# A change to a kernel

A Trainium2 kernel in raw Bass. Each change is traced through the code before it is run; then its result is given, and at the end why.

## The inputs

From the reference program:

~~~python
D_MODEL = 1024
BATCH = 1
SEQ = 256
DEPTH = 2
CHUNK = 64
MEM_LEN = 256
Q_BLOCK = 128
N_MIXERS = 2
DA_HEADS = 6
DA_HEAD_DIM = 64
DA_WIDTH = DA_HEADS * 2 * DA_HEAD_DIM
HG_HEADS = 6
HG_KEY_DIM = 128
HG_VAL_DIM = 128
HG_KEY_WIDTH = HG_HEADS * HG_KEY_DIM
HG_VAL_WIDTH = HG_HEADS * HG_VAL_DIM
MEM_HEADS = 4
MEM_HEAD_DIM = 64
MEM_WIDTH = MEM_HEADS * MEM_HEAD_DIM
MIX_WIDTH = DA_WIDTH + MEM_WIDTH
D_FF_DENSE = 2816
N_EXPERTS = 8
TOP_K = 2
D_FF_EXPERT = 3584
EPS = 1e-6
MASK_VALUE = -1e30
N_A = (DEPTH + 1) // 2
N_B = DEPTH // 2
F32 = jnp.float32
RET_HEADS = 4
RET_DK = 256
RET_DV = 512
RET_CHUNK = 128
MLA_HEADS = 8
MLA_NOPE = 128
MLA_ROPE = 64
MLA_V = 128
MLA_Q_RANK = 256
MLA_KV_RANK = 256
ATTN_Q_BLOCK = 128
MOBA_HEADS = 16
MOBA_DH = D_MODEL // MOBA_HEADS
MOBA_BLOCK = 256
MOBA_TOPK = 3
MOBA_Q_CHUNK = 32
ROPE_THETA = 10000.0
LN_EPS = 1e-5
RMS_EPS = 1e-6
NEG = -1e30
DN_ALPHA = (2.0 * DEPTH) ** 0.25
DN_BETA = (8.0 * DEPTH) ** -0.25
N_ODD = DEPTH // 2
def setup_inputs(seed=0):
    out = dict(first_inputs(seed))
    for name, value in second_inputs(seed + 1).items():
        if name != "x":
            out[name + "_2"] = value
    for name, value in third_inputs(seed + 2).items():
        if name != "x":
            out[name + "_3"] = value
    return out
def setup_inputs(seed=0):
    import zlib
    import numpy as np
    out = dict(_drawn_inputs(seed))
    spreads = {}
    factors = {'a_mem_norm': 8.0,
     'b_out_norm': 3.324,
     'b_mem_norm': 8.0,
     'q_norm_even_2': 8.0,
     'kv_norm_even_2': 8.0,
     'norm_post_3': 2.958,
     'mlstm_conv_b_3': 2.692}
    for name, (base, spread) in spreads.items():
        noise = np.random.default_rng([zlib.crc32(name.encode()), seed]).standard_normal(out[name].shape)
        drawn = base * np.exp(spread * noise) if base else spread * noise
        out[name] = __import__('jax').numpy.asarray(drawn.astype(out[name].dtype))
    for name, factor in factors.items():
        out[name] = (out[name] * factor).astype(out[name].dtype)
    return out
~~~

## The kernel

This version passes the check below. Parts that the changes do not touch are left out, as marked.

~~~python
from contextlib import ExitStack, contextmanager
import numpy as np
import concourse.bass as bass
from concourse import mybir
F32 = mybir.dt.float32
F32R = mybir.dt.float32r
I32 = mybir.dt.int32
U32 = mybir.dt.uint32
ACT = mybir.ActivationFunctionType
ALU = mybir.AluOpType
AX_X = mybir.AxisListType.X
ds = bass.ds
P = 128
S = 256
TT = S // P
D = 1024
DC = D // P
SLOTS = 3
SLOT = 4096
STAGE_SEMS = (range(148, 190), range(190, 232))
NEG = -1e30
def alibi_slopes(n):
    return 2.0 ** (-8.0 * np.arange(1, n + 1) / n)
def constant_arrays():
# ... lines 25 to 31 left out
    causal = np.where(t[None, :] <= t[:, None], 0.0, NEG)
# ... lines 33 to 43 left out
    for half in (64, 32, 16, 8, 4, 2, 1):
# ... lines 45 to 55 left out
    half = np.zeros((P, P))
# ... lines 57 to 64 left out
    c["freq"] = np.stack([np.repeat(ret[:64], 2), np.repeat(ret[64:], 2), np.tile(ang, 4)], 1)
# ... lines 66 to 68 left out
    c["experts"] = np.tile(np.arange(8.0), (P, 1))
# ... lines 70 to 98 left out
        self.eng, self.sem, self.n = eng, sem, 0
# ... lines 100 to 106 left out
    def sem(self, name):
        s = self.stack.enter_context(self.nc.semaphore(name, num=self.sems[self.n]))
        self.n += 1
        return s
# ... lines 111 to 127 left out
    half = nk // 2
# ... lines 129 to 139 left out
    r.acc, r.n, r.tiles, r.rows, r.loads, r.bias = acc, n, tiles, rows, loads or whole, bias
# ... lines 141 to 154 left out
def grouped_loads(w, nk, outer, inner, pick):
    def loads(p):
# ... lines 157 to 165 left out
class Stream:
# ... lines 167 to 194 left out
        m.slot = (r.first + j) % SLOTS
# ... lines 196 to 198 left out
        m.bank, m.before = group % SLOTS, i + group // SLOTS
        m.halves = i * (per * r.parts) + (r.halves + j * r.parts)
# ... lines 201 to 204 left out
    def load(self, sp, r, i, j):
        m = self.place(r, i, j)
        if nonzero(m.uses):
            sp.wait_ge(self.k.panel_used, m.number - (SLOTS - 1))
        for dst, src in (r.loads(m.p) if r.kind != "experts" else r.expert_loads(i + j // r.per_turn, j % r.per_turn)):
            sp.dma_start(dst(self.k.ring[:, m.slot, :]), src).then_inc(self.k.panel_loaded[m.slot], 16)
    def load_range(self, sp, a, b):
        while a < b:
            r, p = self.flat[a]
            n = min(r.count - p, b - a)
            trips = n // r.per_turn if n >= 2 * r.per_turn and a >= SLOTS else 0
            if trips:
                with sp.Fori(0, trips) as i:
                    for j in range(r.per_turn):
                        self.load(sp, r, i, p + j)
            for m in range(trips * r.per_turn, n):
                self.load(sp, r, 0, p + m)
            a += n
    def ahead(self, sp):
        i = self.at
        nxt = self.starts[i + 1] if i + 1 < len(self.starts) else len(self.flat)
        end = min(nxt + SLOTS, len(self.flat))
# ... lines 227 to 229 left out
        self.load_range(sp, self.starts[i] + SLOTS, end)
    def round_weights(self, act, m, halves=(0, 1)):
        k = self.k
        for h in halves[0:m.r.parts]:
            if h == 0:
                act.wait_ge(k.panel_loaded[m.slot], m.landed)
# ... lines 236 to 238 left out
            elif h == 0:
                if nonzero(m.panels_before):
                    act.wait_ge(k.panel_used, m.panels_before)
            elif nonzero(m.number):
                act.wait_ge(k.panel_used, m.number)
            b = (m.buffer + h) % 2
            src = m.r.part_view(k.ring[:, m.slot, :], m.j, h)
            k.nc.scalar.activation(self.part(k.w_hi, b, m), src, ACT.Copy).then_inc(k.hi_ready, 1)
    def rest_of_weights(self, dve, m, halves=(0, 1)):
        k = self.k
        for h in halves[0:m.r.parts]:
            dve.wait_ge(k.hi_ready, m.halves + (h + 1))
            b = (m.buffer + h) % 2
            src = m.r.part_view(k.ring[:, m.slot, :], m.j, h)
# ... lines 253 to 257 left out
    def each(self, eng, r, body):
        trips = r.count // SLOTS if r.count >= 2 * SLOTS and r.acc == 1 and r.group >= SLOTS and r.parts == 2 else 0
        if trips:
            with eng.Fori(0, trips) as i:
                for j in range(SLOTS):
                    body(self.place(r, i, j))
        for p in range(trips * SLOTS, r.count):
# ... lines 265 to 273 left out
    def each_with_next(self, eng, runs, prepare, body, side, evict_first=False):
        for step in side.get(0, ()):
            step()
        self.open_stage(prepare)
        for step in side.get(1, ()):
            step()
        for n, r in enumerate(runs):
            trips = (r.count - 1) // SLOTS if r.count > 2 * SLOTS and r.acc == 1 and r.group >= SLOTS and r.parts == 2 else 0
            if side:
                trips = 0
            if trips:
                with eng.Fori(0, trips) as i:
                    for j in range(SLOTS):
                        prepare(self.place(r, i, j + 1))
                        body(self.place(r, i, j))
            for p in range(trips * SLOTS, r.count):
                if p + 1 < r.count:
                    prepare(self.place(r, 0, p + 1))
                elif n + 1 < len(runs):
                    prepare(self.place(runs[n + 1], 0, 0))
                elif not evict_first:
# ... lines 295 to 298 left out
                for step in side.get(r.first - runs[0].first + p + 2, ()):
                    step()
    def products(self, pe, m, by_chunk=False):
        k, nc, r = self.k, self.k.nc, m.r
        begins, ends = m.j % r.acc == 0, m.j % r.acc == r.acc - 1
        if not r.split:
            pe.wait_ge(k.panel_loaded[m.slot], m.landed)
# ... lines 306 to 309 left out
        for h in range(max(r.parts, 1)):
# ... lines 311 to 315 left out
            else:
                rounds = ((None, ((k.ring[:, m.slot, 0:nk * width].rearrange("p (k c) -> p k c", k=nk), src),)),)
            for o in range(width // P if kind == "F" else r.tiles):
                if r.kind == "R":
                    out = k.ps[:, 2 * m.bank, 0:S]
                elif kind == "F":
                    at = (h * (width // P) + o) * (r.n if r.acc == 1 else 512)
                    out = k.ps[:, 2 * m.bank + at // 512, at % 512:at % 512 + r.n]
                elif r.kind == "FT":
# ... lines 325 to 332 left out
                for n, c in ((n, c) for n in range(len(rounds)) for c in range(nk)):
# ... lines 334 to 341 left out
                    for i, (w, x) in enumerate(passes):
                        if r.kind == "R":
                            lhs, rhs = (k.w_hi, k.w_lo)[n][:, b, c * width:c * width + P], x[:, c, :]
                        elif kind == "F":
# ... lines 346 to 352 left out
                if r.bias is not None and closes and kind == "T":
                    row = r.bias(m.p) if r.kind == "FT" else r.bias(m.p)[:, at:at + width]
# ... lines 355 to 358 left out
    def stage(self, name, side=None, extra=(), source=(), features=None, norm=False, heads=None,
              first_turns=0, last_turns=0, spare="six"):
# ... lines 361 to 367 left out
        with stage(k, name) as st:
            extra_loaded = st.sem("extra_loaded") if extra else None
            steps = side(st) if side else {}
            if features:
                first = self.place(runs[0], 0, 0).bank
                banks = [2 * ((first + 1 + i // 2) % SLOTS) + i % 2 for i in range(4)]
                turn, high, low, self.features_split = features_of(k, st, banks, *features)
                for c in range(DC):
                    steps.setdefault("act", {}).setdefault(0, []).append(lambda c=c: high(c))
                    steps.setdefault("dve", {}).setdefault(0, []).append(lambda c=c: low(c))
# ... lines 378 to 381 left out
            if source:
                source_high = st.sem("source_high")
                self.source_split = st.sem("source_split")
                for q in range(len(source)):
                    steps.setdefault("act", {}).setdefault(q, []).append(lambda q=q: high_parts(q))
                    steps.setdefault("dve", {}).setdefault(q, []).append(lambda q=q: low_parts(q))
# ... lines 388 to 394 left out
            def low_parts(q):
                values, high, low = source[q]
                for i, at in quads(q):
                    if at.start < values.shape[1]:
                        nc.vector.wait_ge(source_high, 2 * q + i + 1)
                        nc.vector.tensor_tensor(low[:, at, :], values[:, at, :], high[:, at, :].bitcast(F32),
# ... lines 401 to 406 stand in the diff
                if extra:
                    sp.wait_ge(extra_loaded, 16 * len(extra))
                for step in steps.get("sp", ()):
                    step()
            @st.block.tensor
            def _(pe):
                beside = steps.get("pe")
                turn_identity(k, first_turns, 7)
                for step in (beside or {}).get(0, ()):
                    step()
                if features:
                    for c in range(DC):
                        turn(c)
                for r in runs:
                    if not beside and not features:
                        self.each(pe, r, lambda m: self.products(pe, m))
                        continue
                    for p in range(r.count):
                        self.products(pe, self.place(r, 0, p), by_chunk=features and r is runs[0] and p == 0)
                        if not beside:
# ... lines 427 to 433 stand in the diff
                    turn_identity(k, last_turns, 2 * next(b for b in range(SLOTS) if b not in used))
                elif last_turns:
                    panels = [(r, p) for r in runs for p in range(r.count)]
                    m = self.place(panels[-3][0], 0, panels[-3][1])
                    pe.wait_ge(k.group_read[m.bank], m.before + 1)
                    turn_identity(k, last_turns, 2 * m.bank)
            @st.block.scalar
            def _(act):
                self.each_with_next(act, runs, lambda m, halves=(0, 1): self.round_weights(act, m, halves),
                                    lambda m: evict(act, m, "act"), steps.get("act", {}))
            @st.block.vector
            def _(dve):
                self.each_with_next(dve, runs, lambda m, halves=(0, 1): self.rest_of_weights(dve, m, halves),
                                    lambda m: evict(dve, m, "dve"), steps.get("dve", {}), evict_first=norm)
            if "pool" in steps:
                @st.block.gpsimd
                def _(pool):
                    for step in steps["pool"]:
                        step()
        self.at += 1
def turn_identity(k, n, bank):
    for _ in range(n):
        k.nc.tensor.transpose(k.ps[:, bank, 0:P], k.ident[:, :], k.ident[:, :])
def to_features(dst, c0=0, func=ACT.Copy, chunks=4, bias=None, scale=1.0):
    def evict(nc, banks, p):
        flat = banks.rearrange("p b n -> p (b n)")
        if bias is None:
            return nc.scalar.activation(dst[:, ds(p * 4 + c0, chunks), :].rearrange("p c n -> p (c n)"),
                                        flat[:, 0:chunks * dst.shape[2]], func, scale=scale)
        n = dst.shape[2]
        for c in range(chunks):
            last = nc.scalar.activation(dst[:, ds(p * 4 + (c0 + c), 1), :].rearrange("p c n -> p (c n)"),
# ... lines 466 to 468 left out
def to_tokens(dst, f0=0, width=512):
    def evict(nc, banks, p):
        return nc.scalar.activation(dst[:, :, ds(p * 512 + f0, width)], banks[:, :, 0:width], ACT.Copy)
# ... lines 472 to 477 left out
def half_features(dst, func=ACT.Copy, bias=None, scale=1.0):
    def evict(nc, bank):
        if bias is None:
            return nc.scalar.activation(dst.rearrange("p c n -> p (c n)"), bank, func, scale=scale)
        for c in range(2):
            last = nc.scalar.activation(dst[:, c, :], bank[:, c * S:(c + 1) * S], func, bias=bias(c))
        return last
    return evict
def half_tokens(dst):
    def evict(nc, bank):
        return nc.scalar.activation(dst, bank.rearrange("p (t n) -> p t n", t=TT), ACT.Copy)
# ... lines 489 to 498 left out
def features_of(k, st, banks, x, out, gain=None, shift=None):
    nc = k.nc
    turned, high_ready, split = st.sem("turned"), st.sem("high_ready"), st.sem("features_split")
# ... lines 502 to 508 left out
    def turn(c):
# ... lines 510 to 515 left out
        last.then_inc(turned, 1)
    def high(c):
        if shifts_first(c):
            if c % 2:
                return
            nc.scalar.wait_ge(turned, pair(c))
# ... lines 522 to 527 left out
        nc.scalar.wait_ge(turned, pair(c))
# ... lines 529 to 549 left out
def layer_scales(k, st, halves, w_gain, w_bias, moments=True):
# ... lines 551 to 580 left out
    def roots():
# ... lines 582 to 584 left out
    return {"act": {0: [request], last_: [roots]},
            "dve": {first: [lambda: half_sums(0)], last_: [lambda: half_sums(1), normalise]}}, normed
def layer_then_rms_scales(k, st, halves, w_gain, w_bias):
    nc = k.nc
    steps, normed = layer_scales(k, st, halves, w_gain, w_bias)
    squares_summed, rms_ready, rms_scale = st.sem("squares_summed"), st.sem("rms_ready"), st.sem("rms_scale")
    run_ = k.stream.jobs[k.stream.at][0]
    bank = k.stream.place(run_, 0, halves[1]).bank
    free = [b for b in range(2 * SLOTS + 2) if b // 2 != bank][0:2 * TT]
# ... lines 594 to 617 left out
def scales_of(k, st, eps=1e-6):
# ... lines 619 to 628 left out
    def first_half():
        nc.vector.wait_ge(squares_summed, 1)
        nc.vector.tensor_scalar(k.stat[:, 4:6], k.stat[:, 0:2], 1.0 / D, eps, ALU.mult, ALU.add).then_inc(half_ready, 1)
    def roots():
# ... lines 633 to 638 left out
    def scales():
# ... lines 640 to 644 left out
    return squares, first_half, roots, scales
def residual_scales(k, st):
    squares, first_half, roots, scales = scales_of(k, st)
# ... lines 648 to 651 left out
        k.nc.scalar.wait_ge(k.group_read[m.bank], m.before + 1)
        squares(half, k.x, junk)
    return {"act": {2: [lambda: added(0)], 3: [lambda: added(1), roots]}, "dve": {2: [first_half], 3: [scales]}}
def input_scales(k, st):
# ... lines 656 to 666 stand in the diff
    return evict
def router_steps(k, st, v, x, gain_row):
    nc = k.nc
    rows_turned = st.sem("rows_turned")
    steps = scaled_tokens(k, st, x, gain_row)
# ... lines 672 to 688 left out
def normed_features(k, name, x, out, gain=None, shift=None, eps=1e-6, second=None, zeros=None):
    nc = k.nc
    with stage(k, name) as st:
# ... lines 692 to 707 left out
        def _(act):
# ... lines 709 to 715 left out
            for c in range(DC):
# ... lines 717 to 727 left out
        def _(dve):
# ... lines 729 to 740 left out
            for c in range(DC):
# ... lines 742 to 748 left out
                elif shift is None:
# ... lines 750 to 754 left out
        def _(pe):
            if gain is not None:
                pe.wait_ge(scaled, TT)
            for c in range(DC):
# ... lines 759 to 763 left out
def feature_norm(k, name, x, heads, per, out, tmp, eps, pieces, center=False, gain=None, one_gain=None, shift=None,
                 gate=None):
    nc = k.nc
    with stage(k, name) as st:
# ... lines 768 to 828 left out
        def _(dve):
            o = Order(dve, dve_order)
            def finish(p):
# ... lines 832 to 835 left out
                dst = of(out, p) if plain else of(x, p)
                if one_gain is None:
                    last = nc.vector.tensor_tensor(dst, of(x, p), spread(root(p), p), ALU.mult)
                else:
                    assert per == 1
                    h = h1 - h0
                    last = nc.vector.scalar_tensor_tensor(dst.rearrange("p h g n -> p (h g) n"),
# ... lines 843 to 872 left out
def head_steps(k, st, parts, gain, tmp, gate=None):
# ... lines 874 to 956 left out
    u.causal = causal
# ... lines 958 to 962 left out
def attention(k, name, groups, work, last_turns=0, scaled=True):
    nc = k.nc
    units = []
    for g, (us, r0, dv, dst, gate) in enumerate(groups):
# ... lines 967 to 973 left out
    with stage(k, name) as st:
# ... lines 975 to 980 left out
        def _(pe):
            for s in range(n_units + 3):
# ... lines 983 to 991 left out
                if 2 <= s <= n_units + 1:
# ... lines 993 to 999 left out
                    for b, rows, first_token, to in u.blocks:
                        for t, at, n in sorted(u.tiles):
                            if t * P < first_token:
                                continue
                            turned = k.ps[0:rows, 2 + m % 2, to + t * P - first_token:to + (t + 1) * P - first_token]
# ... lines 1005 to 1025 left out
        def _(dve):
# ... lines 1027 to 1079 left out
            def outputs(m):
                u, g, _, is_last = units[m]
                if is_last and groups[g][4] is not None:
                    _, r0, dv, dst, gate = groups[g]
# ... lines 1084 to 1094 left out
        def _(act):
            for s in range(n_units + 4):
# ... lines 1097 to 1117 left out
                if s >= 4:
                    m = s - 4
                    u, g, _, is_last = units[m]
                    if is_last and groups[g][4] is None:
                        _, r0, dv, dst, _ = groups[g]
                        act.wait_ge(values_done, m + 1)
                        nc.scalar.activation(dst, k.ps[r0:r0 + dv, 4 + g % 2, 0:S], ACT.Copy).then_inc(out_read, 1)
# ... lines 1125 to 1137 left out
        f0, half = (c - gu) * 4, rows(c) // 2
# ... lines 1139 to 1149 left out
    r.gu, r.tiles, r.experts, r.rows = gu, tiles, experts, rows
    return r
def modulation_sums(k, st, w, v):
    nc = k.nc
    loaded = [nc.alloc_semaphore(f"ada_loaded{i}") for i in range(3)]
# ... lines 1155 to 1178 left out
def swiglu(k, name, x, h_in, hidden, gated, raw, weight=None, extra=(), beside=None, features=None):
    nc, stream = k.nc, k.stream
# ... lines 1181 to 1199 left out
    with stage(k, name) as st:
# ... lines 1201 to 1205 left out
        squares, first_half, roots, scales = scales_of(k, st)
        x_added = st.sem("x_added")
        @st.block.sync
        def _(sp):
            for dst, src in extra:
                sp.dma_start(dst, src).then_inc(extra_loaded, 16)
            stream.ahead(sp)
            if extra:
                sp.wait_ge(extra_loaded, 16 * len(extra))
# ... lines 1215 to 1318 left out
TURNED_ROOM = S * 2 // (TURNED_RANK + 1)
REST = TURNED_ROOM - P
# ... lines 1321 to 1341 left out
def plan_routed(k, v):
# ... lines 1343 to 1360 left out
    half = lambda pair_: tuple(x.rearrange("p c (s n) -> p (c s) n", s=2)[:, 0:DC, :] for x in pair_)
    picked_one = (one_tile("picked_one_hi", 14336, 8), one_tile("picked_one_lo", 15360, 8))
    v.picked = {1: (half(k.h), picked_one)}
    both = pair("picked_both", 14336, 16)[:, :, 0:TURNED_ROOM]
    v.turned = (both[:, 0:DC, :], both[:, DC:2 * DC, :])
# ... lines 1366 to 1388 left out
def routed_experts(k, v, x, final_gain):
    nc, stream = k.nc, k.stream
# ... lines 1391 to 1452 left out
        before = used_before(g, h)
# ... lines 1454 to 1473 left out
    with stage(k, "experts") as st:
# ... lines 1475 to 1479 left out
        turned, slots_ready = st.sem("turned"), st.sem("slots_ready")
# ... lines 1481 to 1484 left out
        half_loaded = [[nc.alloc_semaphore(f"half_loaded{s}_{h}") for h in range(2)] for s in range(SLOTS)]
# ... lines 1486 to 1503 left out
        def _(sp):
            sp.wait_ge(order_ready, 1)
            numbers = {}
            for g, (e, c) in enumerate(order):
# ... lines 1508 to 1511 left out
                if g < SLOTS:
                    sp.wait_ge(k.panel_used, m.number - (SLOTS - 1))
                src = r.gate_up[:, ds(expert * GATE_PANELS + c, 1), :] if c < GATE_PANELS else \
                    r.down[:, ds(expert * DOWN_PANELS + (c - GATE_PANELS), 1), :]
                for h in range(2):
                    cols = slice(h * (SLOT // 2), (h + 1) * (SLOT // 2))
                    if g >= SLOTS:
                        sp.wait_ge(k.lo_ready, r.halves + 2 * (g - SLOTS) + h + 1)
                    sp.dma_start(k.ring[:, m.slot, cols].unsqueeze(1),
                                 src[:, :, cols]).then_inc(half_loaded[m.slot][h], 16)
            sp.wait_ge(picks_made, all_fills)
            sp.dma_start(k.rows[:, 0, :], final_gain).then_inc(final_loaded, 16)
            nxt = stream.starts[stream.at + 1]
            stream.load_range(sp, nxt, min(nxt + SLOTS, len(stream.flat)))
            sp.wait_ge(final_loaded, 16)
        @st.block.tensor
        def _(pe):
# ... lines 1529 to 1555 left out
            def turn_one_hot(e):
# ... lines 1557 to 1567 left out
                last.then_inc(turned, 1)
# ... lines 1569 to 1662 left out
            def down(e, c):
# ... lines 1664 to 1675 left out
                for h in range(2):
                    pe.wait_ge(k.lo_ready, r.halves + 2 * g + h + 1)
                    w_hi, w_lo = (w.rearrange("p (f n) -> p f n", f=2) for w in (high(g, h), low(g, h)))
                    for ff in range(2):
                        f = f0 + 2 * h + ff
                        for t in range(n):
                            at = slice(t * P, min((t + 1) * P, room(e)))
                            rows = at.stop - at.start
                            if turned_rank(e) and t == 1:
                                for d in range(2):
                                    cols = slice(d * 512, (d + 1) * 512)
                                    y = k.ps[:, 6 + d, :]
                                    both = lambda: nc.tensor.matmul(y[0:2 * REST, :], v.hidden_rest[:, f, :],
# ... lines 1689 to 1753 left out
        def _(act):
            def split(g, h):
                act.wait_ge(half_loaded[stream.place(r, 0, g).slot][h], 16 * (g // SLOTS + 1))
# ... lines 1757 to 1837 left out
            def turned_slots(e):
                act.wait_ge(turned, gathered(e) + 1)
# ... lines 1840 to 1919 left out
        def _(dve):
# ... lines 1921 to 2035 left out
            top = k.small[:, 0:16].rearrange("p (t e) -> p t e", t=TT)
            index = k.small_u[:, 0:16].rearrange("p (t e) -> p t e", t=TT)
            index_f = k.small[:, 16:32].rearrange("p (t e) -> p t e", t=TT)
            w = k.small[:, 32:40].rearrange("p (t e) -> p t e", t=TT)
            second = k.small[:, 40:56].rearrange("p (t e) -> p t e", t=TT)
# ... lines 2041 to 2046 left out
            for t in range(TT):
                o(nc.vector.tensor_scalar(v.chosen[:, t, :], k.experts, index_f[:, t, 0:1], None, ALU.is_equal))
                o(nc.vector.tensor_scalar(second[:, t, :], k.experts, index_f[:, t, 1:2], None, ALU.is_equal))
            nc.vector.tensor_tensor(v.chosen, v.chosen, second, ALU.add).then_inc(chosen_ready, 1)
            dve.wait_ge(places_ready, 1)
            o(nc.vector.scalar_tensor_tensor(v.counts, k.ps[:, 0, 16:24], 8.0, k.experts, ALU.mult, ALU.subtract))
# ... lines 2053 to 2056 left out
            o(nc.vector.tensor_tensor(v.rank_of, by_column(v.ranks), by_row(k.experts), ALU.is_equal))
            o(nc.vector.tensor_tensor(v.grid, v.rank_of, by_column(k.experts), ALU.mult))
# ... lines 2059 to 2072 left out
            for t in range(TT):
                o(nc.vector.tensor_scalar(k.expert_weights[:, t, :], k.experts, index_f[:, t, 0:1], w[:, t, 0:1],
# ... lines 2075 to 2151 left out
def load(k, name, pairs):
    with stage(k, name) as st:
        loaded = st.sem("loaded")
        @st.block.sync
        def _(sp):
            for dst, src in pairs:
                sp.dma_start(dst, src).then_inc(loaded, 16)
            sp.wait_ge(loaded, 16 * len(pairs))
# ... lines 2160 to 2162 left out
def plan_block1(k, w):
# ... lines 2164 to 2175 left out
    v.k_tok, v.tmp_b, v.work_b = a(14464, 2, 768), a(16000, 6), a(17536, 6)
    v.ada_parts = [a(2048, 2, 512), a(3072, 2, 512), a(0, 2, 512)]
    v.ada_sums = a(17536, 6, 512)
    plan_routed(k, v)
    v.mem_pairs = [(k.pair_part("mem_a_hi", 4096, 8), k.pair_part("mem_a_lo", 12288, 8)),
# ... lines 2181 to 2191 stand in the diff
                                                     half_features(v.qk[:, 6:8, :]))),
           run("F", w["a_w_in"], 1024, k.h, to_features(v.qk, 8)),
           run("T", w["a_w_in"], 1536, k.h, to_tokens(v.v_tok)),
           run("FT", w["a_w_in"], 2048, k.h, by_halves(half_tokens(v.v_tok[:, :, 512:768]),
                                                       half_features(v.qm, scale=0.125)), halves="TF")])
# ... lines 2197 to 2199 left out
    s.add([run("F", wb, 0, k.h, to_features(v.q)),
           run("FT", wb, 512, k.h, by_halves(half_features(v.q[:, 4:6, :]), half_tokens(v.fz[:, :, 0:256])),
               halves="FT"),
           run("T", wb, 1024, k.h, to_tokens(v.fz, 256)), run("T", wb, 1536, k.h, to_tokens(v.i_tok)),
           run("FT", wb, 2048, k.h, by_halves(half_tokens(v.i_tok[:, :, 512:768]),
                                              half_features(v.g[:, 0:2, :], ACT.Silu)), halves="TF"),
           run("F", wb, 2560, k.h, to_features(v.g, 2, ACT.Silu)),
           run("F", wb, 3072, k.h, to_features(v.qm_b, chunks=2, scale=0.125), width=256)])
    s.add([run("T", w["b_w_out"], 0, v.cat_parts[1:], add_to_residual(k.x), on="dve", count=2, pieces=lambda p: 0)])
    s.add([run("R", w["moe_router"], 0, k.h, router_rows(v.logit_rows), width=EXPERTS, tiles=1)])
    s.add([routed_run(w["moe_w_gate_up"], w["moe_w_down"])])
# ... lines 2211 to 2223 stand in the diff
        order, columns_ready = st.sem("order"), st.sem("columns_ready")
        mean_ready, root_ready = st.sem("mean_ready"), st.sem("root_ready")
        @st.block.sync
        def _(sp):
# ... lines 2228 to 2238 stand in the diff
            for i, name in enumerate(("a_lam_q1", "a_lam_k1", "a_lam_q2", "a_lam_k2")):
                act.dma_start(lam[:, i, :], w[name].flatten().partition_broadcast(P)).then_inc(k.lam_loaded, 16)
            act.wait_ge(mean_ready, 1)
            nc.scalar.activation(k.stat[:, 4:6], k.stat[:, 2:4], ACT.Sqrt).then_inc(root_ready, 1)
            k.stream.round_weights(act, first_panel, (0,))
        @st.block.tensor
        def _(pe):
            pe.wait_ge(ident_loaded, 16)
            turn_identity(k, 24, 0)
        @st.block.vector
        def _(dve):
# ... lines 2250 to 2253 left out
            o(nc.vector.memset(k.small[:, :], 0.0))
# ... lines 2255 to 2265 left out
            dve.wait_ge(ident_loaded, 16)
            for t in range(TT):
                nc.vector.tensor_scalar(k.diag[:, t, :], k.ident[:, :], k.stat[:, 6 + t:7 + t], None, ALU.mult)
            dve.wait_ge(columns_loaded, 16)
# ... lines 2270 to 2276 stand in the diff
    high_b, low_b = v.mem_pairs[1]
    second_high, second_split = st.sem("second_high"), st.sem("second_split")
    gain = lambda i: column(k, "b_mem_norm", i)
    def chunk(c):
        return k.ps[:, banks[c // 2], (c % 2) * S:(c % 2 + 1) * S]
    def high():
        for c in range(DC):
            nc.scalar.wait_ge(k.stream.features_split, 2 * (c // 2) + 2)
            nc.scalar.activation(high_b[:, c, :], chunk(c), ACT.Identity, scale=gain(c)).then_inc(second_high, 1)
    def low():
        for c in range(DC):
            nc.vector.wait_ge(second_high, 2 * (c // 2) + 2)
            nc.vector.scalar_tensor_tensor(low_b[:, c, :], chunk(c), gain(c), high_b[:, c, :].bitcast(F32), ALU.mult,
                                           ALU.subtract).then_inc(second_split, 1)
    lam, lam_order = v.lam_in, st.sem("lam_order")
    lam_sums, lam_exps = st.sem("lam_sums"), st.sem("lam_exps")
    def lambda_sums():
        o = Order(nc.vector, lam_order)
        nc.vector.wait_ge(k.lam_loaded, 64)
        for i in range(2):
            o(nc.vector.tensor_tensor(lam[:, 2 * i, :], lam[:, 2 * i, :], lam[:, 2 * i + 1, :], ALU.mult))
            o(nc.vector.tensor_reduce(k.small[:, i:i + 1], lam[:, 2 * i, :], AX_X, ALU.add))
        nc.vector.memset(k.small[:, 4:5], 0.0).then_inc(lam_sums, 1)
    def lambda_exps():
        nc.scalar.wait_ge(lam_sums, 1)
        nc.scalar.activation(k.small[:, 2:4], k.small[:, 0:2], ACT.Exp).then_inc(lam_exps, 1)
    def lambda_of():
        o = Order(nc.vector, lam_order)
        o.n = 4
        nc.vector.wait_ge(lam_exps, 1)
# ... lines 2307 to 2320 stand in the diff
    for h in range(MEM_HEADS):
        r = 64 * (h % 2)
        u = unit([(qm[r:r + 64, h // 2, :], km[r:r + 64, h // 2, :])],
                 lambda b, h=h: vm[:, b, h * 64:(h + 1) * 64])
        groups.append(([u], r, 64, cat[r:r + 64, 6 + h // 2, :], None))
    return groups
def hgrn_gates(k, v):
    nc = k.nc
    with stage(k, "hgrn_gates") as st:
# ... lines 2330 to 2344 left out
        def _(pe):
            for i in range(24):
                last = nc.tensor.matmul(k.ps[:, 6, i:i + 1], ada_sums[:, i * P:(i + 1) * P], k.ones[:, 0:1],
# ... lines 2348 to 2355 left out
            turn_identity(k, 30, 7)
# ... lines 2357 to 2369 left out
def hgrn_attention(k, v):
    nc = k.nc
    n = HEADS1 * TT
    with stage(k, "hgrn_attention") as st:
# ... lines 2374 to 2382 left out
        def _(pe):
# ... lines 2384 to 2423 left out
            turn_identity(k, 22, 0)
# ... lines 2425 to 2473 left out
                    decay(m + 1)
                mask(m)
def block1(k, w, c, v):
    nc, s = k.nc, k.stream
# ... lines 2478 to 2484 stand in the diff
        us = []
        for m in range(2):
            r = 64 * m
            us.append(unit([(v.qk[r:r + 64, h, :], v.qk[r:r + 64, 6 + h, :])],
                           lambda b, h=h: v.v_tok[:, b, h * P:(h + 1) * P],
                           mask=v.alibi[:, h, :], causal=True, factor=k.neg_lam[:, :] if m else None))
        groups.append((us, 0, P, v.cat[:, h, :], None))
    attention(k, "diff_attention", groups + memory_groups(k, v.qm, v.km[0], v.vm[0], v.cat), v.work)
    s.stage("out_a", heads=lambda st: head_steps(k, st, v.cat_parts, column(k, "a_subln"), v.tmp), side=lambda st: residual_scales(k, st), norm=True, last_turns=36, spare="unused")
# ... lines 2494 to 2501 left out
    s.stage("out_b", heads=lambda st: head_steps(k, st, v.cat_parts, column(k, "b_out_norm"), v.tmp_b, v.g), side=lambda st: residual_scales(k, st), norm=True, last_turns=34, spare="unused",
            extra=[(v.gain_row, w["moe_norm"].partition_broadcast(P))])
    s.stage("router", features=(k.x, k.h, lambda i: column(k, "moe_norm", i)),
            side=lambda st: router_steps(k, st, v, k.x, v.gain_row), extra=[(v.slot_numbers, c["slots"])])
# ... lines 2506 to 2510 left out
def rows_of_eight(w, width=512):
    def loads(p):
        c0, k0 = (p // 3) * width, (p % 3) * 8
        return [(lambda slot, h=h: slot[:, h * 4 * width:(h + 1) * 4 * width].rearrange("p (k c) -> p k c", k=4),
                 w[(k0 + 4 * h) * P:(k0 + 4 * h + 4) * P, c0:c0 + width].rearrange("(k p) c -> p k c", p=P))
                for h in range(2)]
    return loads
def plan_block2(k, w):
# ... lines 2519 to 2522 left out
    v.angle, v.turned, v.cos, v.sin = a(12288, 3), k.xn.rearrange("p t (c n) -> p (t c) n", n=S)[:, 0:4, :], a(18432, 3), a(19200, 3)
# ... lines 2524 to 2533 left out
    def twice(p):
        src = wi[:, 6656:6720].rearrange("(k p) c -> p k c", p=P)
        return [(lambda slot, h=h: slot[:, 0:DC * P].rearrange("p (k c) -> p k c", k=DC)[:, :, h * 64:(h + 1) * 64],
                 src) for h in range(2)]
    s.add([run("F", wi, 0, k.h, to_features(v.rq), count=2), run("F", wi, 1024, k.h, to_features(v.rk), count=2),
# ... lines 2539 to 2541 left out
           run("F", wi, 6656, k.h, to_features(v.kpe, chunks=1), width=P, loads=twice)])
# ... lines 2543 to 2547 left out
    s.add([run("F", wi, 6720, k.h, to_features(v.mg, func=ACT.Silu), count=2),
           run("F", uq, 0, v.mq, to_features(v.qn, scale=scale), count=2, nk=2, loads=split(uq, 192, 0, 128, 4)),
           run("F", uq, 0, v.mq, to_features(v.qpe, scale=scale), nk=2, loads=split(uq, 192, 128, 192, 8)),
           run("F", ukv, 0, v.mkv, to_features(v.kn), count=2, nk=2, loads=split(ukv, 256, 0, 128, 4)),
           run("T", ukv, 0, v.mkv, to_tokens(v.vm), count=2, nk=2, loads=split(ukv, 256, 128, 256, 4))])
# ... lines 2553 to 2555 left out
    s.add([run("T", None, 0, v.cat_parts[0][1:], add_to_residual(k.x, DN_ALPHA), on="dve", count=6, acc=3,
               loads=rows_of_eight(w["w_out_even_2"]), source=lambda p: v.cat_parts[p % 3][1:],
# ... lines 2558 to 2566 left out
def rotation_tables(k, st, w, v):
# ... lines 2568 to 2582 left out
    def angles():
        nc.vector.wait_ge(positions_loaded, 16)
        o(nc.vector.tensor_copy(v.cos[:, 0, :], k.pos[:, :]))
        for j in range(3):
            o(nc.vector.tensor_scalar(v.angle[:, j, :], v.cos[:, 0, :], k.freq[:, j:j + 1], None, ALU.mult))
# ... lines 2588 to 2605 left out
def rotation(k, st, pieces, partner, cos, sin, turned, first, tables_ready=None):
# ... lines 2607 to 2622 left out
    def rotate_(i):
# ... lines 2624 to 2635 left out
        nc.vector.tensor_tensor(grouped(turned[:, 0:n, :]), grouped(banks), tabled(sin), ALU.mult).then_inc(turned_used, 1)
# ... lines 2637 to 2639 left out
        nc.vector.tensor_tensor(x, x, turned[:, 0:n, :], ALU.add).then_inc(rotated, 1)
    return {"pe": {first + i + 2: [lambda i=i: turn(i)] for i in range(len(pieces))},
            "dve": {first + i + 2: [lambda i=i: rotate_(i)] for i in range(len(pieces))}}
def even_steps(k, st, w, v):
    tables, tables_ready = rotation_tables(k, st, w, v)
    pieces = [(x[:, 4 * (i % 2):4 * (i % 2) + 4, :], i) for i, x in enumerate((v.rq, v.rq, v.rk, v.rk))]
    steps = rotation(k, st, pieces, k.pair_rot, v.cos[:, 0:2, :], v.sin[:, 0:2, :], v.turned, 6, tables_ready)
    return {"act": tables["act"], "pe": steps["pe"], "dve": {**tables["dve"], **steps["dve"]}}
def odd_steps(k, st, v):
    pieces = [(x[:, 4 * (i % 2):4 * (i % 2) + 4, :], i) for i, x in enumerate((v.q2, v.q2, v.k2, v.k2))]
    return rotation(k, st, pieces, k.half_rot, v.cos[:, 2:3, :], v.sin[:, 2:3, :], v.turned, 1)
def latent_norm(k, st, v):
# ... lines 2652 to 2654 left out
    ones, root = k.diag[:, 0, :], k.norm_row[:, 0:512]
    halves = v.mq_mkv.rearrange("p (h g) n -> p h g n", h=2)
    def prepare():
        nc.vector.tensor_scalar(ones, k.ones[:, :], 1.0 / (2 * P), None, ALU.mult).then_inc(ones_ready, 1)
    def squares():
        nc.scalar.activation(v.qm_squares, v.mq_mkv, ACT.Square).then_inc(squared, 1)
    def sums():
        nc.tensor.wait_ge(ones_ready, 1)
        nc.tensor.wait_ge(squared, 1)
        for h in range(2):
            for g in range(2):
                last = nc.tensor.matmul(k.ps[:, 6, h * S:(h + 1) * S], ones, v.qm_squares[:, 2 * h + g, :],
                                        start=(g == 0), stop=(g == 1))
        last.then_inc(sums_ready, 1)
    def roots():
# ... lines 2670 to 2683 left out
def retention_norm(k, st, v, latent_root_ready):
# ... lines 2685 to 2694 left out
    def prepare():
        nc.vector.tensor_scalar(k.ones_n[:, :], k.ones[:, :], 1.0 / (4 * P), None, ALU.mult).then_inc(ones_ready, 1)
# ... lines 2697 to 2721 left out
    def roots(h):
# ... lines 2723 to 2735 left out
def mla_steps(k, st, v):
# ... lines 2737 to 2739 left out
    prepare, sums, centre, squares, square_sums, roots, finish, root_ready = retention_norm(k, st, v, lat_root_ready)
# ... lines 2741 to 2763 left out
    pe[end].insert(0, lambda: k.nc.tensor.wait_ge(root_ready, RET_HEADS))
# ... lines 2765 to 2810 left out
def block2(k, w, c, v, extra=()):
# ... lines 2812 to 2823 left out
    s.stage("out_even", source=v.cat_parts, first_turns=26, last_turns=72,
            side=lambda st: layer_scales(k, st, (2, 5), w["ln_g_2"][0], w["ln_b_2"][0])[0])
# ... lines 2826 to 2833 left out
    s.stage("out_odd", source=[v.cat2_parts], extra=extra, first_turns=26, last_turns=96,
            side=lambda st: layer_then_rms_scales(k, st, (0, 1), w["ln_g_2"][1], w["ln_b_2"][1]))
# ... lines 2836 to 2864 left out
    def F(c0, dst, key, func=ACT.Identity, count=1, chunks=4, width=512, first=0):
        return run("F", wi, c0, k.h, to_features(dst, func=func, chunks=chunks, bias=biased(key, first)), count=count,
                   width=width)
    def T(c0, dst, row_, count=1, width=512):
# ... lines 2869 to 2912 left out
    steps, at = {}, 0
# ... lines 2914 to 2918 left out
def causal_conv(k, st, x_pad, out, taps, key, work, rounds, counts, bias=None, ready=None):
    n = out.shape[1]
    engine, sems = k.nc.vector, {}
# ... lines 2922 to 2927 left out
    def step(tap, c):
        w = column(k, key, tap * n + c)
        src = x_pad[:, c, tap:tap + S]
        if ready and (tap, c) == min((t, d) for t, d in order if d == c):
            ready(engine, c)
        if tap == 0:
            if bias is None:
                ins = engine.tensor_scalar(out[:, c, :], src, w, None, ALU.mult)
            else:
                ins = engine.tensor_scalar(out[:, c, :], src, w, bias(c), ALU.mult, ALU.add)
        else:
            if (tap - 1, c) in position:
                engine.wait_ge(tap_done, position[(tap - 1, c)] + 1)
            ins = engine.scalar_tensor_tensor(out[:, c, :], src, w, out[:, c, :], ALU.mult, ALU.add)
        ins.then_inc(tap_done, 1)
    return {"dve": spread_over([lambda tc=tc: step(*tc) for tc in order], counts)}, sems
def lstm_fields(k, v):
    f = Fields()
    small = k.lstm
# ... lines 2947 to 2951 left out
def decay_steps(k, st, v):
# ... lines 2953 to 2968 left out
    def sums():
# ... lines 2970 to 2972 left out
        nc.tensor.matmul(k.ps[:, 6, 4:8], k.upper[:, :], lf[:, 4:8], start=False, stop=True).then_inc(sums_ready, 1)
# ... lines 2974 to 3066 left out
    nc, stream = k.nc, k.stream
# ... lines 3068 to 3071 left out
    steps, done = causal_conv(k, st, v.qk_pad, v.qk, QK_CONV, "conv", [(c, 0, QK_CONV) for c in range(16)], 4,
                              [(4, 10), (5, 10), (6, 10), (7, 10), (8, 8), (9, 8), (10, 8)], ready=ready)
# ... lines 3074 to 3084 left out
    for engine, more in decay_steps(k, st, v).items():
# ... lines 3086 to 3088 left out
def conformer_conv(k, st, v, u_pad, work, counts, ready=None):
    steps, done = causal_conv(k, st, u_pad, v.u, CONF_K, "dw", work, len(work), counts,
                              bias=lambda i: column(k, "conf_dw_b_3", i), ready=ready)
    return {**steps, "done": done}
def wide_norm(k, st, x, heads, per, out, tmp, gain, gate, shift=None, eps=1e-5):
# ... lines 3094 to 3117 left out
    def prepare():
        nc.vector.tensor_scalar(k.ones_n[:, :], k.ones[:, :], 1.0 / (per * P), None, ALU.mult).then_inc(ones_ready, 1)
# ... lines 3120 to 3136 left out
    def roots():
        nc.scalar.wait_ge(squares_ready, 1)
        nc.scalar.activation(root, all_of(first), ACT.Sqrt, bias=k.eps(eps)).then_inc(root_ready, 1)
    n.roots = roots
# ... lines 3141 to 3159 left out
        for half in range(2):
# ... lines 3161 to 3166 left out
    nc, stream = k.nc, k.stream
# ... lines 3168 to 3219 left out
def compressed_keys(k, v):
    nc = k.nc
    with stage(k, "compressed_keys") as st:
        ready, turned, hidden_ready = st.sem("ready"), st.sem("turned"), st.sem("hidden_ready")
        @st.block.tensor
        def _(pe):
# ... lines 3226 to 3229 left out
            last.then_inc(turned, 1)
# ... lines 3231 to 3242 left out
        def _(dve):
            dve.wait_ge(turned, 1)
# ... lines 3245 to 3263 left out
    steps = {2 * b + p + 2: [lambda b=b, p=p: add(b, p)] for b in (1, 2) for p in range(2)}
# ... lines 3265 to 3279 left out
def gated_end(k, st, v, out):
    nc = k.nc
    steps = gate_gains(k, st, v)
    squares_summed, mean_ready, root_ready = st.sem("squares_summed"), st.sem("mean_ready"), st.sem("root_ready")
    gained, scale_ready, x_done = st.sem("gained"), st.sem("scale_ready"), st.sem("x_done")
    stored = nc.alloc_semaphore("stored")
# ... lines 3286 to 3327 left out
def block3(k, w, c, v, out):
    s = k.stream
    s.stage("in_lstm", last_turns=14, spare="third", features=(k.x, k.h, lambda i: k.c_cols[:, 16 + i:17 + i], lambda i: k.c_cols[:, 8 + i:9 + i]),
            side=lambda st: qk_conv(k, st, v))
# ... lines 3332 to 3339 left out
    cmp_mask = k.cmp_mask[:, :].rearrange("p (t n) -> p t n", t=TT)
# ... lines 3341 to 3355 left out
def build(nc, w, c, out, parts=(1, 2, 3)):
# ... lines 3357 to 3372 left out
    k.ident, k.ones, k.upper = sb("ident", [P, P]), sb("ones", [P, P]), sb("upper", [P, P])
    k.pair_rot, k.half_rot = sb("pair_rot", [P, P]), sb("half_rot", [P, P])
    k.ones_n, k.causal, k.freq = sb("ones_n", [P, P]), sb("causal", [P, TT * S]), sb("freq", [P, 3])
    k.cmp_mask, k.experts = sb("cmp_mask", [P, TT * 15]), sb("experts", [P, 8])[:, :]
# ... lines 3377 to 3381 left out
    k.small, k.small_u = sb("small", [P, 64]), sb("small_u", [P, 16], U32)
# ... lines 3383 to 3389 left out
    k.ps = nc.alloc_psum_tensor("ps", [P, 8, 512], F32)
    k.stages, k.used_sems = 0, None
    k.panel_used = nc.alloc_semaphore("panel_used")
    k.panel_loaded = [nc.alloc_semaphore(f"panel_loaded{i}") for i in range(SLOTS)]
    k.hi_ready, k.lo_ready = nc.alloc_semaphore("hi_ready"), nc.alloc_semaphore("lo_ready")
    k.first_half_used = nc.alloc_semaphore("first_half_used")
    k.group_read = [nc.alloc_semaphore(f"group_read{i}") for i in range(SLOTS)]
    k.stream = Stream(k)
# ... lines 3398 to 3401 left out
        k.stream = Stream(k)
# ... lines 3403 to 3449 left out
~~~

## The check

Each version is built for the chip and then run in the instruction-level simulator with its race detector on. The run must end, and the outputs must be finite and agree with the reference within bounds. A version can fail by a data race, a semaphore race, a deadlock, NaN or inf, wrong values, a read of memory that it has not written, or a refusal by the build. The simulator fills memory that was never written with NaN and refuses most reads of bytes that still belong to an earlier tile.

## Change 1, to the kernel above

~~~diff
--- before.py
+++ after.py
@@ -401,6 +401,8 @@
                                                 ALU.subtract).then_inc(self.source_split, 1)
             @st.block.sync
             def _(sp):
+                for step in steps.get("sp_first", ()):
+                    step()
                 for dst, src in extra:
                     sp.dma_start(dst, src).then_inc(extra_loaded, 16)
                 self.ahead(sp)
@@ -427,7 +429,9 @@
                             continue
                         for step in beside.get(r.first - runs[0].first + p + 2, ()):
                             step()
-                if last_turns and spare == "six":
+                if last_turns and spare == "turned":
+                    turn_identity(k, last_turns, 4)
+                elif last_turns and spare == "six":
                     turn_identity(k, last_turns, 6)
                 elif last_turns and spare == "unused":
                     used = [self.place(runs[-1], 0, i).bank for i in range(2)]
@@ -656,11 +660,9 @@
     squares, first_half, roots, scales = scales_of(k, st)
     junk = lambda t: k.ps[:, 6 + t, :]
     def both():
-        k.nc.scalar.wait_ge(k.x_loaded, 16)
         squares(0, k.x, junk)
         squares(1, k.x, junk)
-    return {"act": {2: [both], 3: [roots]},
-            "dve": {2: [first_half], 3: [scales]}}
+    return {"act": {2: [both, roots]}, "dve": {2: [first_half, scales]}}
 def router_rows(rows):
     def evict(nc, banks, p):
         return nc.scalar.activation(rows, banks[0:EXPERTS, 0, 0:S], ACT.Copy)
@@ -2181,11 +2183,16 @@
                    (k.pair_part("mem_b_hi", 14336, 8), k.pair_part("mem_b_lo", 16384, 8))]
     v.cat_parts = (v.cat, k.pair_part("cat_hi", 4096, 8), k.pair_part("cat_lo", 2048, 8))
     s = k.stream
+    def column_halves(kv):
+        def half(h):
+            return (lambda slot: slot.rearrange("p (k c) -> p k c", k=DC)[:, :, h * 256:(h + 1) * 256],
+                    kv.rearrange("(k p) c -> p k c", p=P)[:, :, h * 256:(h + 1) * 256])
+        return lambda p: [half(0), half(1)]
     runs = []
     for i, m in enumerate("ab"):
         kv = w[f"{m}_w_mem_kv"]
         runs.append(run("FT", kv, 0, v.mem_pairs[i], by_halves(half_features(v.km[i]), half_tokens(v.vm[i])),
-                        halves="FT"))
+                        halves="FT", loads=column_halves(kv)))
     s.add(runs)
     s.add([run("F", w["a_w_in"], 0, k.h, to_features(v.qk, scale=0.125)),
            run("F", w["a_w_in"], 512, k.h, by_halves(half_features(v.qk[:, 4:6, :], scale=0.125),
@@ -2211,13 +2218,9 @@
     return v
 def setup(k, w, c, v):
     nc = k.nc
-    small = [(k.ones, "ones"), (k.upper, "upper"), (k.causal, "causal"),
-             (k.pair_rot, "pair_rot"), (k.half_rot, "half_rot"), (k.freq, "freq"), (k.cmp_mask, "cmp_mask"),
-             (k.experts, "experts")]
     lam = v.lam_in
     first_panel = k.stream.place(k.stream.jobs[0][0], 0, 0)
-    k.x_loaded, k.small_loaded = nc.alloc_semaphore("x_loaded"), nc.alloc_semaphore("small_loaded")
-    k.small_arrays, k.lam_loaded = len(small), nc.alloc_semaphore("lam_loaded")
+    k.lam_loaded = nc.alloc_semaphore("lam_loaded")
     with stage(k, "setup") as st:
         mem_loaded, ident_loaded = st.sem("mem_loaded"), st.sem("ident_loaded")
         columns_loaded = st.sem("columns_loaded")
@@ -2228,11 +2231,7 @@
             for t in range(TT):
                 sp.dma_start(v.mem_tok[:, t, :], w["mem"][t * P:(t + 1) * P, :]).then_inc(mem_loaded, 16)
             sp.dma_start(k.ident[:, :], c["ident"]).then_inc(ident_loaded, 16)
-            k.stream.load_range(sp, 0, 2)
-            sp.dma_start(k.x[:, :, :], w["x"].rearrange("(t p) d -> p t d", p=P)).then_inc(k.x_loaded, 16)
-            for dst, name in small:
-                sp.dma_start(dst[:, :], c[name]).then_inc(k.small_loaded, 16)
-            k.stream.load_range(sp, 2, SLOTS)
+            k.stream.load_range(sp, 0, 1)
         @st.block.scalar
         def _(act):
             act.dma_start(k.cols[:, 0:N_COLS], w["columns"]).then_inc(columns_loaded, 16)
@@ -2270,7 +2269,7 @@
             at = COL["a_subln"]
             nc.vector.tensor_scalar(k.cols[:, at:at + 1], k.cols[:, at:at + 1], 1.0 - LAM_INIT, None,
                                     ALU.mult).then_inc(columns_ready, 1)
-def second_memory(k, st, v, steps):
+def second_memory(k, st, w, c, v, steps):
     nc = k.nc
     first = k.stream.place(k.stream.jobs[0][0], 0, 0)
     banks = [2 * ((first.bank + 1 + i // 2) % SLOTS) + i % 2 for i in range(4)]
@@ -2307,14 +2306,26 @@
         o(nc.vector.tensor_tensor(k.neg_lam[:, 0:1], k.small[:, 3:4], k.small[:, 2:3], ALU.subtract))
         o(nc.vector.tensor_scalar(k.neg_lam[:, 0:1], k.neg_lam[:, 0:1], LAM_INIT, None, ALU.subtract))
         o(nc.vector.tensor_copy(k.neg_lam[:, 1:2], k.neg_lam[:, 0:1]))
+    small = [(k.ones, "ones"), (k.upper, "upper"), (k.causal, "causal"),
+             (k.pair_rot, "pair_rot"), (k.half_rot, "half_rot"), (k.freq, "freq"), (k.cmp_mask, "cmp_mask"),
+             (k.experts, "experts")]
+    x_loaded, small_loaded = st.sem("x_loaded"), st.sem("small_loaded")
+    def requests():
+        k.stream.load_range(nc.sync, 1, 2)
+        nc.sync.dma_start(k.x[:, :, :], w["x"].rearrange("(t p) d -> p t d", p=P)).then_inc(x_loaded, 16)
+        k.stream.load_range(nc.sync, 2, SLOTS)
+        for dst, name in small:
+            nc.sync.dma_start(dst[:, :], c[name]).then_inc(small_loaded, 16)
+    steps["act"][2].insert(0, lambda: nc.scalar.wait_ge(x_loaded, 16))
     steps["act"][2].insert(0, lambda_exps)
     steps["dve"][2].insert(0, lambda_sums)
-    steps["dve"][3].append(lambda_of)
+    steps["dve"][3] = [lambda_of]
     steps["act"].setdefault(1, []).append(high)
     steps["dve"].setdefault(1, []).append(low)
     steps["dve"][0] = [lambda: k.stream.rest_of_weights(nc.vector, first, (0,))]
     steps["pe"] = {2: [lambda: nc.tensor.wait_ge(second_split, DC)]}
-    steps["sp"] = [lambda: nc.sync.wait_ge(k.small_loaded, 16 * k.small_arrays)]
+    steps["sp_first"] = [requests]
+    steps["sp"] = [lambda: nc.sync.wait_ge(small_loaded, 16 * len(small))]
     return steps
 def memory_groups(k, qm, km, vm, cat):
     groups = []
@@ -2478,7 +2489,7 @@
     s.stage("mem_kv", extra=[(v.alibi.rearrange("p c n -> p (c n)"), c["alibi"]),
                              (k.c_cols[:, 0:8], w["c_3"].flatten().rearrange("(k p) -> p k", p=P))],
             features=(v.mem_tok, v.mem_pairs[0], lambda i: column(k, "a_mem_norm", i)),
-            side=lambda st: second_memory(k, st, v, input_scales(k, st)))
+            side=lambda st: second_memory(k, st, w, c, v, input_scales(k, st)), last_turns=14, spare="turned")
     s.stage("in_a", features=(k.x, k.h, lambda i: column(k, "a_norm_mix", i)))
     groups = []
     for h in range(HEADS1):
~~~

### Trace

1. The diff in order:
 - `stage`: SP runs new `sp_first` steps before `extra` and `ahead`.
 - `stage`: `spare == "turned"` sends the last turns to PSUM bank 4.
 - `input_scales`: the wait on `k.x_loaded` goes; `roots` and `scales` move from step 3 to step 2.
 - `plan_block1`: `column_halves` makes each mem_kv panel two DMAs into one ring slot.
 - `setup`: the `small` list and two global semaphores go; only panel 0 is requested.
 - `second_memory`: gains `w, c`, stage semaphores `x_loaded` and `small_loaded`, and `requests`; `dve[3]` becomes `[lambda_of]`.
 - `block1`: new call, `last_turns=14, spare="turned"`.

2. Requests and the ring. Setup calls `load_range(sp, 0, 1)`: panel 0, slot 0. `requests` calls `load_range(nc.sync, 1, 2)`, giving slot 1, then x, then `load_range(nc.sync, 2, SLOTS)`, giving slot 2, then eight small arrays. `ahead` continues from `self.starts[i] + SLOTS` = 3. The two runs hold panels 0 and 1, so the next start is 2 and the end is 5: panels 3 and 4. No panel is skipped or doubled. The `Fori` branch needs `a >= SLOTS`, so these three requests are unrolled and work on `nc.sync`. Panels 0 to 2 are the first use of their slots. Could panel 3 on slot 0 block something needed earlier? It comes after every request in `requests`, so its `panel_used` wait holds back neither x, panel 1 nor the small arrays. Closed.

3. Two DMAs per panel. The slot has 4096 elements; with k = 8, c is 512. Half 0 writes columns 0:256 of each k, half 1 writes 256:512. Together they cover 8 * 2 * 256 = 4096 elements, with no overlap. Source and destination are both [128, 8, 256], with the last dim contiguous. Each DMA adds 16 to `panel_loaded[m.slot]`, so panel 0 brings 32. Is `m.landed` 32? Its formula is left out. What is printed: `load` iterates whatever `r.loads(m.p)` returns, and the passing `rows_of_eight` and `twice` return two pairs, while `grouped_loads` is another form. The bookkeeping therefore already handles runs with two DMAs through `loads=`. The Trainium skill's DMA page warns that two DMAs sharing a semaphore can satisfy a partial count; here only the full sum of both is useful, and the next load of that slot waits for `panel_used`. The k-major layout matches the other printed loaders; `part_view` and the default loader are left out.

4. Setup's use of panel 0. ACT runs `round_weights(act, first_panel, (0,))`, which waits for `panel_loaded[0]` at `m.landed` and reads the slot. Panel 0 is still requested in setup. Panel 1 is first read in mem_kv by ACT's `prepare`, behind its own `landed` wait, and SP has issued it first. No cycle there.

5. x. The writer is the `k.x` DMA with `x_loaded`. The `act[2]` list starts as `[both, roots]`; the first insertion puts the wait in front, the second puts `lambda_exps` in front of that. The result is `[lambda_exps, wait x_loaded 16, both, roots]`. One DMA gives 16, so `both` reads x after it has landed. in_a's feature turns read x in the next stage, after ACT has passed this wait in this one. Closed.

6. Small arrays. Eight DMAs give 128, and SP waits for `16 * len(small)` = 128 before the stage ends. Does anything read them sooner? In the passing code the only printed wait was also at the end of mem_kv, and printed setup and mem_kv work uses `ident`, `diag`, `cols`, `stat` and `small`, not `ones`, `upper` or `causal`. The stage semaphores are fully counted before the stage is left. `requests` takes `c` from the parameter; the `for c in range(DC)` loops are local to `high` and `low`, so they do not rebind it.

7. Step 2 as a possible deadlock. DVE list: `[lambda_sums, first_half, scales]`. ACT list: as in step 5. DVE `lambda_sums` waits for `lam_loaded` 64, from setup's four DMAs, then gives `lam_sums` 1. ACT `lambda_exps` passes, x lands, squares give `squares_summed`. DVE `first_half` passes and gives `half_ready`. ACT `roots` follows, then DVE `scales`. The bodies of `roots` and `scales` are partly left out, but `residual_scales` shows `[added(1), roots]` against `[scales]`, the same exchange. ACT's preparation of panel 1 comes before step 2 in `each_with_next`, as does DVE's, so PE's panel 1 does not depend on this exchange. `lambda_of` at DVE step 3 waits for `lam_exps` 1, already given.

8. `scales` now runs one panel earlier. If it rewrites `k.diag`, is PE still reading it? The mem_kv turns that read scaled identities come before any product. DVE reaches step 2 only after its step 0 low parts and step 1 `low`, whose chain runs through `features_split` 8 and `second_high` 8, and these come after all eight turns. Panel 1's products read ring splits and `mem_pairs[1]`, not `diag`. So the earlier write has no later reader in this stage. Setup's `stat` uses are a stage behind.

9. Bank 4. With `first.bank` 0, `banks` for i = 0..3 is 2, 3, 4, 5. Chunks 4 and 5 sit in bank 4. Readers are the first split, then `high` (ACT) and `low` (DVE) of the second memory. PE step 2, between panel 0 and panel 1, waits for `second_split` >= 8; the eighth increment follows DVE's last low, and that waited for `second_high` 8, so ACT's reads are done too. Panel 1 goes to group bank 1, that is PSUM banks 2 and 3. The 14 turns into `k.ps[:, 4, 0:P]` come later on PE, which the Trainium skill's TensorE page describes as completing matmuls in program order. Squares write junk to banks 6 and 7, so ACT shares no bank with the turns. Does the last eviction touch bank 4? It reads 2 and 3. The ident operand was loaded in setup. The next stage starts with panel 2 in banks 4 and 5, behind the stage boundary.

10. Budget. mem_kv gains two stage semaphores; a range has 42, and the printed names of this stage come to far fewer. Two global ones disappear. No memory is added. The other stages get no `sp_first` and keep their `spare` values.

11. Weighing. No step yields a fault. The least visible point is the 32 that `landed` must expect, supported by other loaders with two pairs. The riskiest new access is the turns' write to bank 4, closed by `nc.tensor.wait_ge(second_split, DC)`. The forecast is that the version passes.

Verdict before the run: it passes the check (chance of passing: 84 in 100).

### Result

The version passed the check. It also gave the right result on a Trainium2 chip.

## Why change 1 passed

A near version failed with a data race:

~~~text
PsumBankConflict: PSUM bank conflict (core 0): PE WRITE(ps) and the earlier Activation READ(ps) both use PSUM bank 0, partitions 0-31, and nothing orders them: the earlier instruction is Activation instruction #27 and engine PE is only synchronized with Activation instructions through #26.
Prior Instruction I-503 : ACT Activation wait:S[panel_used]>=1 out=[dt.float32@arena_set:[[21250, 128], [1, 512]]] in=[dt.float32@ps_set:[[4096, 128], [1, 512]], 0, 1, 0] func=ActivationFunctionType.Copy 
[cut]
~~~

From that version to this one:

~~~diff
--- before.py
+++ after.py
@@ -430,5 +430,7 @@
                         for step in beside.get(r.first - runs[0].first + p + 2, ()):
                             step()
-                if last_turns and spare == "six":
+                if last_turns and spare == "turned":
+                    turn_identity(k, last_turns, 4)
+                elif last_turns and spare == "six":
                     turn_identity(k, last_turns, 6)
                 elif last_turns and spare == "unused":
@@ -2488,5 +2490,5 @@
                              (k.c_cols[:, 0:8], w["c_3"].flatten().rearrange("(k p) -> p k", p=P))],
             features=(v.mem_tok, v.mem_pairs[0], lambda i: column(k, "a_mem_norm", i)),
-            side=lambda st: second_memory(k, st, w, c, v, input_scales(k, st)), last_turns=14, spare="unused")
+            side=lambda st: second_memory(k, st, w, c, v, input_scales(k, st)), last_turns=14, spare="turned")
     s.stage("in_a", features=(k.x, k.h, lambda i: column(k, "a_norm_mix", i)))
     groups = []
~~~

The deciding place is where `turn_identity(k, last_turns, ...)` writes. PE issues the 14 turns after panel 1's products, and nothing orders those products behind ACT's eviction of panel 0.

With `spare="unused"`, `used` covers the group banks of `place(runs[-1], 0, i)` for i = 0 and 1. These are groups 1 and 2, so `next(...)` gives 0 and the turns write PSUM bank 0. That bank holds panel 0's output. The message names PE's write and ACT's `Copy` read (#27, I-503), with PE synchronized only through #26. The read's 512 elements and `panel_used>=1` fit panel 0's eviction.

With `"turned"` the write goes to bank 4. With first group bank 0, `banks` is 2, 3, 4, 5, so chunks 4 and 5 lie in bank 4. The second memory's low parts wait for `second_high` up to 8. PE's step 2 runs `nc.tensor.wait_ge(second_split, DC)` before panel 1, so ACT's and DVE's reads of bank 4 are finished. Panel 1 uses banks 2 and 3, and the squares' junk uses 6 and 7.

The rule, given by the message and by the Trainium skill's PSUM page, is that two engines' accesses to one bank and quadrant need an order, reads included.

The trace in hindsight. The forecast was right. Step 9 decided it: banks 2, 3, 4, 5, chunks 4 and 5 in bank 4, and eight increments of `second_split`, the eighth of which follows `second_high` 8. Step 3 rested on the left-out `landed` formula and `part_view`; the simulator pass and the right result on the chip settle that the two DMAs per panel are counted. Steps 7 and 8 leaned on partly left-out bodies of `roots`, `scales` and the feature split; the pass fits their account. The trace did not test which bank `"unused"` would have chosen, which is where the near version raced.

To carry over. When spare PE transposes are added at the end of a stage, check that PE itself has waited behind the last ScalarE and VectorE access, read or write, of the chosen PSUM bank. A bank outside the last groups may still be under eviction in a stage with only two panels.
